# A change to a kernel

A Trainium2 kernel in Tile for eight cores. Each change is traced through the code before it is run; then its result is given, and at the end why.

## The inputs

From the reference program:

~~~python
D_MODEL = 1024
BATCH = 1
SEQ = 1024
DEPTH = 1
GRID_W = 64
CTX_LEN = 256
CHUNK = 64
EPS = 1e-6
NEG_BIG = -1e30
ML_HEADS = 4
ML_QK = D_MODEL // 8
ML_V = D_MODEL // 4
GLA_HEADS = 4
GLA_QK = D_MODEL // 8
GLA_V = D_MODEL // 4
GLA_RANK = 16
GLA_TAU = 16.0
CONV_K = 3
N_GROUPS = 4
EXPERTS_PER_GROUP = 4
N_EXPERTS = N_GROUPS * EXPERTS_PER_GROUP
TOP_K = 2
D_EXPERT = D_MODEL // 2
MOE_BLOCK = 128
ML_QK_W = ML_HEADS * ML_QK
ML_V_W = ML_HEADS * ML_V
GLA_QK_W = GLA_HEADS * GLA_QK
GLA_V_W = GLA_HEADS * GLA_V
IN_SIZES = (ML_QK_W, ML_QK_W, ML_V_W, ML_V_W, 4 * ML_HEADS,
            GLA_QK_W, GLA_QK_W, GLA_V_W, GLA_V_W, 2 * GLA_RANK,
            D_MODEL, D_MODEL)
IN_WIDTH = sum(IN_SIZES)
kernel_name = 'hybrid_mlstm_gla_hmoe_dit'
_drawn_inputs = setup_float32
def setup_float32(seed: int = 0) -> dict:
    key = jax.random.key(0)
    ks = jax.random.split(key, 26)
    def nrm(k, shape, scale):
        return jax.random.normal(k, shape, jnp.float32) * scale
    L = DEPTH
    d = D_MODEL
    inv = d ** -0.5
    gate_offset = jnp.array([0.0, 3.0], jnp.float32)[None, None, :, None]
    return {
        'x': nrm(ks[0], (BATCH, SEQ, d), 1.0),
        'c': nrm(ks[1], (BATCH, d), 1.0),
        'ctx': nrm(ks[2], (BATCH, CTX_LEN, d), 1.0),
        'c_ctx': nrm(ks[3], (d,), 1.0),
        'w_mod': nrm(ks[4], (L, d, 6 * d), 0.5 * inv),
        'b_mod': nrm(ks[5], (L, 6 * d), 0.01),
        'g_norm1': 1.0 + nrm(ks[6], (L, d), 0.1),
        'w_in': nrm(ks[7], (L, d, IN_WIDTH), inv),
        'ml_conv': nrm(ks[8], (L, CONV_K, CONV_K, 2 * ML_QK_W), 1.0 / CONV_K),
        'ml_conv_b': nrm(ks[9], (L, 2 * ML_QK_W), 0.01),
        'b_mgate': (nrm(ks[10], (L, 2, 2, ML_HEADS), 0.1) + gate_offset).reshape(L, 4 * ML_HEADS),
        'ml_norm': 1.0 + nrm(ks[11], (L, ML_V_W), 0.1),
        'gla_w2': nrm(ks[12], (L, 2, GLA_RANK, GLA_QK_W), GLA_RANK ** -0.5),
        'gla_b2': nrm(ks[13], (L, 2, GLA_QK_W), 0.01),
        'gla_norm': 1.0 + nrm(ks[14], (L, GLA_V_W), 0.1),
        'w_proj_m': nrm(ks[15], (L, ML_V_W, d), ML_V_W ** -0.5),
        'w_proj_g': nrm(ks[16], (L, GLA_V_W, d), GLA_V_W ** -0.5),
        'w_out': nrm(ks[17], (L, d, d), inv),
        'g_norm2': 1.0 + nrm(ks[18], (L, d), 0.1),
        'w_grp': nrm(ks[19], (L, d, N_GROUPS), inv),
        'b_grp': nrm(ks[20], (L, N_GROUPS), 0.01),
        'w_rexp': nrm(ks[21], (L, d, N_EXPERTS), inv),
        'b_rexp': nrm(ks[22], (L, N_EXPERTS), 0.01),
        'w_up': nrm(ks[23], (L, N_EXPERTS, d, 2 * D_EXPERT), inv),
        'w_down': nrm(ks[24], (L, N_EXPERTS, D_EXPERT, d), D_EXPERT ** -0.5),
        'g_final': 1.0 + nrm(ks[25], (d,), 0.1),
    }
def setup_float32(seed=0):
    import zlib
    import numpy as np
    out = dict(_drawn_inputs(seed))
    spreads = {}
    factors = {'ctx': 4.483,
     'c_ctx': 6.714,
     'b_mod': 4.567,
     'ml_conv_b': 23.532,
     'ml_norm': 4.913,
     'gla_w2': 2.827,
     'gla_b2': 27.295,
     'gla_norm': 4.153,
     'b_grp': 36.402,
     'b_rexp': 33.886}
    for name, (base, spread) in spreads.items():
        noise = np.random.default_rng([zlib.crc32(name.encode()), seed]).standard_normal(out[name].shape)
        drawn = base * np.exp(spread * noise) if base else spread * noise
        out[name] = __import__('jax').numpy.asarray(drawn.astype(out[name].dtype))
    for name, factor in factors.items():
        out[name] = (out[name] * factor).astype(out[name].dtype)
    return out
def setup_inputs():
    return {k: jnp.asarray(v).astype(jnp.bfloat16) for k, v in setup_float32(0).items()}
~~~

## The kernel

This version passes the check below. Parts that the changes do not touch are left out, as marked.

~~~python
import math
import concourse.bass as bass
from concourse import mybir
from concourse.kernels.custom_comms.mesh import tile_mesh_allgather_device
from concourse.kernels.custom_comms.operand import DstId, remote_transfer
from concourse.libnrt import PhysicalAddress, get_dma_mask_from_physical, logical_to_physical_core_id
F32 = mybir.dt.float32
BF = mybir.dt.bfloat16
ACT = mybir.ActivationFunctionType
ALU = mybir.AluOpType
AX = mybir.AxisListType
ds = bass.ds
GROUPS = [list(range(8))]
EPS = 1e-6
QSCALE = 128.0 ** -0.5
# ... lines 16 to 30 left out
def kernel(tc, ins, outs):
    nc = tc.nc
    V, S, G, T, Y = nc.vector, nc.scalar, nc.gpsimd, nc.tensor, nc.sync
# ... lines 34 to 45 left out
    with ExitStack() as es:
# ... lines 47 to 55 left out
        def pb(shape, dt=F32):
            return psB.tile(shape, dt, name="pb")
# ... lines 58 to 109 left out
        def late_loads():
            S.copy(out=wpm[0:1, 0, 0:1], in_=vsb[0:1, 4, 0:1])
            Y.dma_start(out=wpm[:], in_=ins["w_proj_m"][0].rearrange("(k p) n -> p k n", p=128))
            Y.dma_start(out=wr[:, :, 0:4], in_=ins["w_grp"][0].rearrange("(k p) n -> p k n", p=128))
            Y.dma_start(out=wr[:, :, 4:20], in_=ins["w_rexp"][0].rearrange("(k p) n -> p k n", p=128))
            Y.dma_start(out=br[:, 0:4], in_=ins["b_grp"][0:1, :].to_broadcast([128, 4]))
            Y.dma_start(out=br[:, 4:20], in_=ins["b_rexp"][0:1, :].to_broadcast([128, 16]))
            Y.dma_start(out=g2b[:], in_=ins["g_norm2"][0:1, :].to_broadcast([128, 1024]))
            Y.dma_start(out=gfb[:], in_=ins["g_final"][:].unsqueeze(0).to_broadcast([128, 1024]))
            Y.dma_start(out=ydram[:, :].rearrange("(p c) (a d) -> p (c a) d", p=128, d=256), in_=zrow[:].unsqueeze(1).to_broadcast([128, 32, 256]))
# ... lines 120 to 124 left out
        V.tensor_copy(out=idb[:], in_=idf[:])
# ... lines 126 to 145 left out
        pcols = pb([128, 64], BF)
        T.transpose(pcols[:, 0:60], rows[:, :], idb[0:60, 0:60])
        cols = cst.tile([128, 64], F32, name="cols")
        V.tensor_copy(out=cols[:, 0:60], in_=pcols[:, 0:60])
        cth = cst.tile([128, 16], F32, name="cth")
        S.activation(out=cth[:], in_=cols[:, 0:16], func=ACT.Tanh, scale=0.5)
        V.scalar_tensor_tensor(out=cth[:], in0=cth[:], scalar=1.0, in1=cols[:, 0:16], op0=ALU.add, op1=ALU.mult)
        cs = cst.tile([128, 2, 8], BF, name="cs")
        V.tensor_scalar(out=cs[:].rearrange("p a b -> p (a b)"), in0=cth[:], scalar1=0.5, scalar2=None, op0=ALU.mult)
# ... lines 155 to 159 left out
        V.scalar_tensor_tensor(out=xn[:], in0=xo[:], scalar=1.0, in1=xo[:], op0=ALU.mult, op1=ALU.mult, accum_out=ss[:, 0:1])
        V.scalar_tensor_tensor(out=cn[:], in0=xc[:], scalar=1.0, in1=xc[:], op0=ALU.mult, op1=ALU.mult, accum_out=ss[0:32, 1:2])
# ... lines 162 to 168 left out
        V.tensor_copy(out=hsend[:, :, 0:128], in_=pt[:])
# ... lines 170 to 172 left out
        V.tensor_copy(out=hsend[:, :, 128:160], in_=pt[:])
        hT0 = early.tile([128, 8, 8, 160], BF, name="hT0")
        tile_mesh_allgather_device(tc, hT0[:].rearrange("p r k t -> p r (k t)"), hsend[:].rearrange("p k t -> p (k t)"), "R p f -> S p R f", replica_groups=GROUPS, stream="h")
        def mod_part(wm, nv):
            pm = pb([128, 2, 2])
# ... lines 178 to 184 left out
        V.tensor_tensor(out=mine1[:], in0=pm[:], in1=bc(cols[:, 24:26], 2), op=ALU.add)
# ... lines 186 to 199 left out
        V.tensor_copy(out=W[0:1, 0, 256:257], in_=hT0[0:1, 0, 0, 0:1])
# ... lines 201 to 215 left out
        def mod2():
            for p in range(2):
                pm = mod_part(wmod2[:, p, :, :], 1)
                V.tensor_tensor(out=mine2[:, p, :], in0=pm[:, :, 0], in1=cols[:, 26 + 2 * p:28 + 2 * p], op=ALU.add)
# ... lines 220 to 241 left out
        def load_proj():
            Y.dma_start(out=wpg, in_=ins["w_proj_g"][0].rearrange("(k p) n -> p k n", p=128))
            Y.dma_start(out=wout, in_=ins["w_out"][0].rearrange("(k p) n -> p k n", p=128))
# ... lines 245 to 254 left out
        def fin_send(c, y):
            pt = pb([128, 2, 128], BF)
# ... lines 257 to 279 left out
        def mlstm():
            ar = tc.sbuf_pool(name="arm", bufs=1)
            aw = tc.sbuf_pool(name="armw", bufs=3)
            with ar as ar, aw as aw:
# ... lines 284 to 291 left out
                dgs = ar.tile([128, 18, 128], BF, name="dgs")
                for i in range(18):
                    V.tensor_scalar(out=dgs[:, i, :], in0=idb[:], scalar1=cols[:, 32 + i:33 + i], scalar2=None, op0=ALU.mult)
# ... lines 295 to 327 left out
                qk = ar.tile([128, 2, 1280], BF, name="qk")
                for j in range(2):
                    for si, (s0, sn) in enumerate(SEG):
# ... lines 331 to 333 left out
                        if si == 0:
                            for dx in range(3):
                                T.matmul(pt[:, 0:256], lhsT=dgs[:, j * 9 + 3 + dx, :], rhs=qkc[:, dx:dx + 256], start=(dx == 0), stop=(dx == 2))
                        else:
                            r0 = 8 * (si - 1)
                            for dy in range(3):
                                for dx in range(3):
                                    i = dy * 3 + dx
                                    T.matmul(pt[:].rearrange("p (r c) -> p r c", c=64), lhsT=dgs[:, j * 9 + i, :], rhs=qkx[j][:, r0 + dy:r0 + dy + 8, dx:dx + 64], start=(i == 0), stop=(i == 8))
                        S.activation(out=qk[:, j, s0:s0 + sn], in_=pt[:, 0:sn], func=ACT.Silu, bias=cols[:, 30 + j:31 + j])
                def vo(c):
                    pt = proj_vo(c)
                    if c >= 2:
                        tg = aw.tile([128, 256], BF, name="tg")
                        S.activation(out=tg[:], in_=pt[:, 256:512], func=ACT.Tanh, scale=0.5)
                        V.scalar_tensor_tensor(out=gate[:, c - 2, :], in0=tg[:], scalar=1.0, in1=nrh[:], op0=ALU.add, op1=ALU.mult)
                rev = ar.tile([128, 128], F32, name="rev")
                G.affine_select(out=rev[:], in_=onesf[:], pattern=[[1, 128]], compare_op=ALU.is_equal, fill=0.0, base=-127, channel_multiplier=1)
                colt = {nm: ar.tile([128, 2, 10], F32, name="col" + nm) for nm in ("g", "wu", "enm")}
                cbk = ar.tile([128, 2, 10], F32, name="cbk")
                cm = ar.tile([128, 2, 10], F32, name="cm")
                def token_order(dst, src):
                    V.tensor_copy(out=dst[:, 0:2], in_=src[:, 0:2][:, ::-1])
                    V.tensor_copy(out=dst[:, 2:10], in_=src[:, 2:10][:, ::-1])
                def columns(row, fwd, bwd):
                    pt = pb([128, 10, 33])
                    for c in range(10):
                        T.transpose(pt[:, c, :], row[:, c * 128:(c + 1) * 128], idf[0:33, 0:33])
                    V.tensor_copy(out=fwd, in_=pt[:, :, 0])
                    V.tensor_copy(out=bwd, in_=pt[:, :, 32])
                columns(g, colt["g"][:, 0, :], cbk[:, 0, :])
                prv = pb([128, 10])
                T.matmul(prv[:], lhsT=rev[:], rhs=cbk[:, 0, :], start=True, stop=True)
                token_order(colt["g"][:, 1, :], prv)
                ends = ar.tile([128, 2, 10], F32, name="ends")
                prev = ar.tile([128, 2, 10], F32, name="prev")
                dec = ar.tile([128, 2, 10], F32, name="dec")
                pes = [pb([128, 10]) for _ in range(2)]
                for d in range(2):
                    T.matmul(pes[d][:], lhsT=onesf[32 * d:32 * d + 1, :], rhs=M[32 * d:32 * d + 1, 127:1280:128], start=True, stop=True)
                pts = []
                for d in range(2):
                    for s0, sn in SEG[1:]:
                        pt = (pa if d else pc)([128, 512])
                        T.matmul(pt[:], lhsT=onesf[32 * d:32 * d + 1, :], rhs=(M[0:1, s0:s0 + sn] if d == 0 else bview(M, s0, sn)), start=True, stop=True)
                        pts.append(pt)
                V.tensor_copy(out=ends[:, 0, :], in_=pes[0][:])
                token_order(ends[:, 1, :], pes[1])
                V.tensor_copy(out=prev[:, 0, 1:10], in_=ends[:, 0, 0:9])
                V.tensor_copy(out=prev[:, 0, 0:1], in_=ends[:, 0, 0:1])
                V.tensor_copy(out=prev[:, 1, 0:9], in_=ends[:, 1, 1:10])
                V.tensor_copy(out=prev[:, 1, 9:10], in_=ends[:, 1, 0:1])
                V.tensor_copy(out=prev[:, 1, 1:2], in_=ends[:, 1, 1:2])
                V.tensor_tensor(out=dec[:], in0=prev[:], in1=ends[:], op=ALU.subtract)
                zero = ar.tile([128, 1], F32, name="zero")
                S.activation(out=zero[:], in_=qk[:, 1, 1279:1280], func=ACT.Copy, scale=0.0)
                lnq = ar.tile([128, 1], F32, name="lnq")
                S.activation(out=lnq[:], in_=qk[:, 1, 1279:1280], func=ACT.Copy, scale=0.0, bias=math.log(QSCALE))
                V.tensor_tensor(out=colt["wu"][:], in0=colt["g"][:], in1=ends[:], op=ALU.subtract)
                S.activation(out=colt["wu"][:], in_=colt["wu"][:], func=ACT.Exp, bias=zero[:])
                vo(0)
                vo(1)
                D = ar.tile([128, 2, 8, 128], BF, name="D")
                wq = ar.tile([128, 2, 8, 128], BF, name="wq")
                for d in range(2):
                    for hf in range(2):
                        ps3 = pts[2 * d + hf][:].rearrange("p (c t) -> p c t", t=128)
                        aD = aw.tile([128, 4, 128], F32, name="aD")
                        V.tensor_tensor(out=aD[:], in0=bc(colt["g"][:, d, 2 + 4 * hf:6 + 4 * hf], 128), in1=ps3, op=ALU.subtract)
                        sg_ = 1 if d == 0 else -1
                        G.affine_select(out=aD[:], in_=aD[:], pattern=[[0, 4], [sg_, 128]], compare_op=ALU.is_ge, fill=NEG, base=0, channel_multiplier=-sg_)
                        aW = aw.tile([128, 4, 128], F32, name="aW")
                        V.tensor_tensor(out=aW[:], in0=bc(prev[:, d, 2 + 4 * hf:6 + 4 * hf], 128), in1=ps3, op=ALU.subtract)
                        S.activation(out=D[:, d, 4 * hf:4 * hf + 4, :], in_=aD[:], func=ACT.Exp, bias=zero[:])
                        S.activation(out=wq[:, d, 4 * hf:4 * hf + 4, :], in_=aW[:], func=ACT.Exp, bias=lnq[:])
                    if d == 0:
                        vo(2)
                        vo(9)
                S.activation(out=dec[:], in_=dec[:], func=ACT.Exp, bias=zero[:])
                columns(M, cm[:, 0, :], cbk[:, 0, :])
                columns(Fc, cm[:, 1, :], cbk[:, 1, :])
                V.tensor_tensor(out=cbk[:, 0, :], in0=cbk[:, 0, :], in1=cbk[:, 1, :], op=ALU.add)
                V.tensor_tensor(out=colt["enm"][:, 0, :], in0=cm[:, 0, :], in1=cm[:, 1, :], op=ALU.add)
                prv = pb([128, 10])
                T.matmul(prv[:], lhsT=rev[:], rhs=cbk[:, 0, :], start=True, stop=True)
                token_order(colt["enm"][:, 1, :], prv)
                V.tensor_scalar(out=colt["enm"][:], in0=colt["enm"][:], scalar1=-88.0, scalar2=None, op0=ALU.max)
                S.activation(out=colt["enm"][:], in_=colt["enm"][:], func=ACT.Exp, scale=-1.0, bias=zero[:])
                kw = ar.tile([128, 2, 10, 128], BF, name="kw")
                for (c0, cn) in ((0, 2), (2, 8)):
                    pt = pb([128, 8, 128], BF)
                    for c in range(cn):
                        T.transpose(pt[:, c, :], qk[:, 1, (c0 + c) * 128:(c0 + c + 1) * 128], idb[:])
                    for d in range(2):
                        V.tensor_tensor(out=kw[:, d, c0:c0 + cn, :], in0=pt[:, 0:cn, :], in1=bc(colt["wu"][:, d, c0:c0 + cn], 128), op=ALU.mult)
                vo(3)
                vo(8)
# ... lines 431 to 445 stand in the diff
                vorder = [0, 1, 2, 9, 3, 8, 4, 7, 5, 6]
                rd = ar.tile([128, 2, 8], F32, name="rd")
                def dens(cs):
                    den = pb([128, 2, 8])
                    for c in cs:
                        for d in range(2):
                            T.matmul(den[:, d, c:c + 1], lhsT=P[:, d, c, :], rhs=vsb[:, 2 + c, 256:257], start=True, stop=False)
                            T.matmul(den[:, d, c:c + 1], lhsT=qw[:, d, c, :], rhs=Cb[:, d, c, 256:257], start=False, stop=True)
                    sl = slice(cs[0], cs[1] + 1, cs[1] - cs[0])
                    V.scalar_tensor_tensor(out=rd[:, :, sl], in0=den[:, :, sl], scalar=-1.0, in1=colt["enm"][:, :, 2 + cs[0]:3 + cs[1]:cs[1] - cs[0]], op0=ALU.mult, op1=ALU.max)
                    V.tensor_tensor(out=rd[:, :, sl], in0=rd[:, :, sl], in1=den[:, :, sl], op=ALU.max)
                    V.reciprocal(out=rd[:, :, sl], in_=rd[:, :, sl])
                def stage_h(c):
                    hs = aw.tile([128, 256], F32, name="hs", bufs=4)
                    nm = pa([128, 2, 256])
                    for d in range(2):
                        T.matmul(nm[:, d, :], lhsT=P[:, d, c, :], rhs=vsb[:, 2 + c, 0:256], start=True, stop=False)
                        T.matmul(nm[:, d, :], lhsT=qw[:, d, c, :], rhs=Cb[:, d, c, 0:256], start=False, stop=True)
# ... lines 464 to 479 stand in the diff
                        T.matmul(pt[:], lhsT=kw[:, d, j, :], rhs=vsb[:, j, 0:257], start=True, stop=True)
                        if i == 0:
                            V.tensor_copy(out=Cs[:, d, :], in_=pt[:])
                        else:
# ... lines 484 to 489 stand in the diff
                            pipe.step(c, stage_h(c))
                pipe.flush()
        def gla():
            ar = tc.sbuf_pool(name="garm", bufs=1)
            aw = tc.sbuf_pool(name="garmw", bufs=3)
            with ar as ar, aw as aw:
                nrm = ar.tile([128, 256], BF, name="gnrm")
                Y.dma_start(out=nrm[:], in_=ins["gla_norm"][0:1, ds(hd * 256, 256)].to_broadcast([128, 256]))
                w2p = ar.tile([32, 2, 128], BF, name="w2p")
                G.memset(w2p[:], 0.0)
                for d in range(2):
                    Y.dma_start(out=w2p[16 * d:16 * d + 16, d, :], in_=ins["gla_w2"][0, d][:, ds(hd * 128, 128)])
                Y.dma_start(out=W[:, :, 800:1312], in_=win[:, :, ds(hd * 512 + 6192, 512)])
                lrT = ar.tile([32, 1280], BF, name="lrT")
                for si, (s0, sn) in enumerate(SEG):
                    pt = proj_T(lambda k: W[:, k, 768:800], si)
                    S.copy(out=lrT[:, s0:s0 + sn], in_=pt[0:32, 0:sn])
                nrh = ar.tile([128, 256], BF, name="nrh")
                V.tensor_scalar(out=nrh[:], in0=nrm[:], scalar1=0.5, scalar2=None, op0=ALU.mult)
                ob = ar.tile([128, 128], BF, name="ob")
                G.memset(ob[:], 1.0)
                bdm = ar.tile([128, 4, 32], BF, name="bdm")
                G.affine_select(out=bdm[:], in_=ob[:].rearrange("p (a b) -> p a b", b=32), pattern=[[-32, 4], [0, 32]], compare_op=ALU.is_ge, fill=0.0, base=0, channel_multiplier=1)
                G.affine_select(out=bdm[:], in_=bdm[:], pattern=[[32, 4], [0, 32]], compare_op=ALU.is_ge, fill=0.0, base=31, channel_multiplier=-1)
                msk = ar.tile([128, 2, 128], BF, name="msk")
                bflat = bdm[:].rearrange("p a b -> p (a b)")
                G.affine_select(out=msk[:, 0, :], in_=bflat, pattern=[[1, 128]], compare_op=ALU.is_ge, fill=0.0, base=0, channel_multiplier=-1)
                G.affine_select(out=msk[:, 1, :], in_=bflat, pattern=[[-1, 128]], compare_op=ALU.is_ge, fill=0.0, base=0, channel_multiplier=1)
                rmask = ar.tile([128, 2, 4, 128], BF, name="rmask")
                G.memset(rmask[:], 1.0)
                G.memset(rmask[:, 0, :, 0:1], 0.0)
                G.memset(rmask[:, 1, :, 127:128], 0.0)
                qt = ar.tile([128, 2, 8, 128], BF, name="qt")
                qh = ar.tile([128, 2, 8, 128], BF, name="qh")
                kh = ar.tile([128, 2, 8, 128], BF, name="kh")
                qo = ar.tile([128, 2, 8, 128], BF, name="qo")
                kk = ar.tile([128, 2, 3, 8, 128], BF, name="kk")
                G.memset(kk[:], 0.0)
                G.memset(qo[:], 0.0)
                kn = ar.tile([128, 2, 10, 128], BF, name="kn")
                dec = ar.tile([128, 2, 10], F32, name="gdec")
                b = ar.tile([128, 1280], F32, name="gb")
                qkf = qkp[:].rearrange("p a b -> p (a b)")
                qs = qkf[:, 0:1024].rearrange("p (c t) -> p c t", t=128)
                ks = qkf[:, 1024:2304].rearrange("p (c t) -> p c t", t=128)
                I16 = 1.0 / 16
                mns, abs_ = [], []
                for d in range(2):
                    mn = aw.tile([128, 1280], F32, name="mn", tag="f", bufs=4)
                    ab = aw.tile([128, 1280], F32, name="ab", tag="f", bufs=4)
                    mns.append(mn)
                    abs_.append(ab)
                    for (s0, sn) in SEG:
                        pt = pa([128, 512])
                        T.matmul(pt[:, 0:sn], lhsT=w2p[:, d, :], rhs=lrT[:, s0:s0 + sn], start=True, stop=True)
                        S.activation(out=ab[:, s0:s0 + sn], in_=pt[:, 0:sn], func=ACT.Abs, bias=cols[:, 50 + d:51 + d])
                        V.tensor_scalar(out=mn[:, s0:s0 + sn], in0=pt[:, 0:sn], scalar1=cols[:, 50 + d:51 + d], scalar2=0.0, op0=ALU.add, op1=ALU.min)
                    S.activation(out=ab[:], in_=ab[:], func=ACT.Exp, scale=-1.0)
                onec = ar.tile([128, 1], F32, name="onec")
                S.activation(out=onec[:], in_=abs_[1][:, 0:1], func=ACT.Copy, scale=0.0, bias=1.0)
                for d in range(2):
                    S.activation(out=abs_[d][:], in_=abs_[d][:], func=ACT.Ln, bias=onec[:])
                for si in (1, 2):
                    pt = proj_T(lambda k: W[:, k, 0:128], si)
                    S.activation(out=qs[:, 4 * si - 4:4 * si, :], in_=pt[:].rearrange("p (c t) -> p c t", t=128), func=ACT.Copy, scale=QSCALE)
                for si, (s0, sn) in enumerate(SEG):
                    pt = proj_T(lambda k: W[:, k, 128:256], si)
                    S.copy(out=ks[:, s0 // 128:(s0 + sn) // 128, :], in_=pt[:, 0:sn].rearrange("p (c t) -> p c t", t=128))
                for c in range(10):
                    pt = proj_vo(c)
                    if c == 4:
                        late_loads()
                    if c == 8:
                        mod2()
                    if c >= 2:
                        tg = aw.tile([128, 256], BF, name="gtg")
                        S.activation(out=tg[:], in_=pt[:, 256:512], func=ACT.Tanh, scale=0.5)
                        V.scalar_tensor_tensor(out=tg[:], in0=tg[:], scalar=1.0, in1=pt[:, 256:512], op0=ALU.add, op1=ALU.mult)
                        G.tensor_tensor(out=gate[:, c - 2, :], in0=tg[:], in1=nrh[:], op=ALU.mult)
                for d in range(2):
# ... lines 570 to 590 left out
                    for (c0, cn) in ((0, 2), (2, 8)):
                        pt = pb([128, 8, 128], BF)
# ... lines 593 to 628 left out
                def scores(c):
# ... lines 630 to 632 left out
                    so = pb([128, 128])
# ... lines 634 to 656 left out
                for i in range(9):
# ... lines 658 to 667 left out
                    if i < 4:
# ... lines 669 to 671 left out
                        if i == 3:
                            load_proj()
# ... lines 674 to 686 left out
        inc = cca.remote_dma_broadcast_einops(rcv[:], pay[:], remote_sem=cca.sems[0], rearrange="R P S F -> S P R F")
# ... lines 688 to 699 left out
        V.tensor_copy(out=wup[0:1, :, 0, :].rearrange("p g (s c) -> p g s c", s=2)[:, :, :, 0], in_=rcvm[0:1, 0, 0:8].rearrange("p (g s) -> p g s", s=2))
        wdn = post.tile([128, 4, 2, 1024], BF, name="wdn")
        V.tensor_copy(out=wdn[0:1, :, 0, 0], in_=rcvm[0:1, 0, 0:4])
# ... lines 703 to 711 left out
        HALF = [slice(n * 512, (n + 1) * 512) for n in range(2)]
        def transpose_half(src, dst, n):
            pt = pb([128, 4, 128], BF)
# ... lines 715 to 718 left out
        V.tensor_copy(out=ev2b[:], in_=ev2[:])
# ... lines 720 to 731 left out
        V.scalar_tensor_tensor(out=A2c[:], in0=ev2[:, 0:4, 2:4], scalar=1.0, in1=cols[:, 52:60].rearrange("p (r b) -> p r b", b=2), op0=ALU.add, op1=ALU.mult)
        wrA = post.tile([128, 8, 20], BF, name="wrA")
        V.tensor_tensor(out=wrA[:], in0=wr[:], in1=bc(A2c[:].rearrange("p r b -> p (r b)"), 20), op=ALU.mult)
# ... lines 735 to 777 left out
        plb = pb([128, 20])
# ... lines 779 to 781 left out
        V.tensor_tensor(out=lgb[:], in0=plb[:], in1=br[:], op=ALU.add)
# ... lines 783 to 788 left out
        V.tensor_tensor(out=st2[:, 2:3], in0=st2[:, 0:1], in1=st2[:, 1:2], op=ALU.add)
        V.tensor_scalar(out=st2[:, 2:3], in0=st2[:, 2:3], scalar1=1.0 / 1024, scalar2=EPS, op0=ALU.mult, op1=ALU.add)
# ... lines 791 to 798 left out
        plg = pb([128, 20])
# ... lines 800 to 802 left out
        V.scalar_tensor_tensor(out=lg[:], in0=plg[:], scalar=st2[:, 3:4], in1=lgb[:], op0=ALU.mult, op1=ALU.add)
# ... lines 804 to 808 left out
        V.tensor_reduce(out=gm, in_=lg[:, 0:4], axis=AX.X, op=ALU.max)
        V.tensor_scalar(out=eg, in0=lg[:, 0:4], scalar1=gm, scalar2=None, op0=ALU.subtract)
        ohg = rt[:, 8:12]
        V.scalar_tensor_tensor(out=ohg, in0=lg[:, 0:4], scalar=gm, in1=desc4[:, 0:4], op0=ALU.is_equal, op1=ALU.mult)
        S.activation(out=eg, in_=eg, func=ACT.Exp, accum_out=gs)
        V.tensor_reduce(out=rt[:, 2:3], in_=ohg, axis=AX.X, op=ALU.max)
        off = rt[:, 12:16]
        V.tensor_scalar(out=off, in0=ohg, scalar1=rt[:, 2:3], scalar2=NEG, op0=ALU.not_equal, op1=ALU.mult)
        le = rt[:, 16:32]
        V.tensor_tensor(out=le.rearrange("p (g e) -> p g e", e=4), in0=lg[:, 4:20].rearrange("p (g e) -> p g e", e=4), in1=bc(off, 4), op=ALU.add)
# ... lines 819 to 826 left out
        V.scalar_tensor_tensor(out=le2, in0=oh1, scalar=-2e30, in1=le, op0=ALU.mult, op1=ALU.add)
        V.tensor_reduce(out=m2, in_=le2, axis=AX.X, op=ALU.max)
        V.tensor_tensor(out=rt[:, 36:37], in0=m2, in1=m1, op=ALU.subtract)
        S.activation(out=rt[:, 37:38], in_=rt[:, 36:37], func=ACT.Exp)
        V.scalar_tensor_tensor(out=oh2, in0=le2, scalar=m2, in1=desc4[:], op0=ALU.is_equal, op1=ALU.mult)
        V.tensor_reduce(out=rt[:, 35:36], in_=oh2, axis=AX.X, op=ALU.max)
        V.scalar_tensor_tensor(out=rt[:, 38:39], in0=rt[:, 37:38], scalar=1.0, in1=gs, op0=ALU.add, op1=ALU.mult)
        V.reciprocal(out=rt[:, 39:40], in_=rt[:, 38:39])
        wts = rt[:, 96:112]
        V.tensor_scalar(out=oh2, in0=oh2, scalar1=rt[:, 35:36], scalar2=rt[:, 37:38], op0=ALU.is_equal, op1=ALU.mult)
        V.tensor_tensor(out=wts, in0=oh1, in1=oh2, op=ALU.add)
        V.tensor_scalar(out=wts16[:], in0=wts, scalar1=rt[:, 39:40], scalar2=None, op0=ALU.mult)
# ... lines 839 to 848 left out
        V.tensor_scalar(out=mkb[:].rearrange("p g c -> p c g"), in0=wsel, scalar1=0.0, scalar2=None, op0=ALU.is_gt)
        prk = pb([128, 36])
# ... lines 851 to 854 left out
        ptot = pb([128, 4])
# ... lines 856 to 858 left out
        V.tensor_reduce(out=wsum[:], in_=wsel, axis=AX.X, op=ALU.add)
        pre = post.tile([128, 4, 8], F32, name="pre")
        V.scalar_tensor_tensor(out=pre[:], in0=mkb[:], scalar=8192.0, in1=rank, op0=ALU.mult, op1=ALU.add)
# ... lines 862 to 864 left out
        V.tensor_reduce(out=pri[:], in_=pre[:].rearrange("p g c -> p c g"), axis=AX.X, op=ALU.max)
        nbt = post.tile([128, 4, 8], F32, name="nbt")
        V.tensor_copy(out=pre1, in_=pri[:])
        V.tensor_tensor(out=nbt[:], in0=bc(ptot[:], 8), in1=thr[:].unsqueeze(1).to_broadcast([128, 4, 8]), op=ALU.is_gt)
        slo = post.tile([128, 8], I32, name="slo")
        V.tensor_single_scalar(out=slo[:], in_=pri[:], scalar=127, op=ALU.bitwise_and)
        V.tensor_copy(out=slot, in_=slo[:])
# ... lines 872 to 878 left out
        V.tensor_tensor(out=stm[:], in0=mkb[:], in1=bc(cum[:, 0:32:8], 8), op=ALU.mult)
        V.tensor_tensor(out=qst, in0=pre1, in1=slot, op=ALU.subtract)
        V.tensor_reduce(out=bst, in_=stm[:].rearrange("p g c -> p c g"), axis=AX.X, op=ALU.add)
        for c in (2, 3):
            slot_oh(c)
        V.scalar_tensor_tensor(out=blk, in0=bst, scalar=128.0, in1=qst, op0=ALU.mult, op1=ALU.add)
        ohb = post.tile([128, 8, 4, NB], BF, name="ohb")
        slot_oh(4)
        V.tensor_tensor(out=ohb[:, :, 3, :], in0=iob128[:, 0:NB].unsqueeze(1).to_broadcast([128, 8, NB]), in1=bc(blk, NB), op=ALU.is_equal)
        S.activation(out=ohb[:, :, 0, :], in_=ohb[:, :, 3, :], func=ACT.Copy, scale=iop[:])
        slot_oh(5)
        V.tensor_tensor(out=ohb[:, :, 1, :], in0=ohb[:, :, 3, :], in1=bc(iob[:, 0:8], NB), op=ALU.mult)
        V.tensor_tensor(out=ohb[:, :, 2, :], in0=ohb[:, :, 3, :], in1=bc(wsum[:], NB), op=ALU.mult)
        plist = pb([128, 4, NB])
# ... lines 893 to 899 left out
        V.tensor_copy(out=lst[:, 0, :], in_=plist[:, 0, :])
        V.scalar_tensor_tensor(out=idx0[:], in0=plist[:, 1, :], scalar=128.0, in1=lst[:, 0, :], op0=ALU.mult, op1=ALU.add)
        keep_warm(9, ohb[:].rearrange("p c a b -> p (c a b)")[:, 0:128])
        V.scalar_tensor_tensor(out=lst[:, 1, :], in0=plist[:, 1, :], scalar=128.0, in1=lst[:, 0, :], op0=ALU.mult, op1=ALU.add)
        V.tensor_scalar(out=lst[:, 0, :], in0=plist[:, 3, :], scalar1=-4096.0, scalar2=4096.0, op0=ALU.mult, op1=ALU.add)
# ... lines 905 to 922 left out
        def blk_in(xg):
            xgT = wk.tile([128, 8, 128], BF, name="xgT")
            pt = pb([128, 8, 128], BF)
# ... lines 926 to 940 left out
        def blk_act(ac):
            pt2 = pb([128, 2, 128], BF)
# ... lines 943 to 1039 left out
~~~

## The check

Each version is built for the chip and then run in the instruction-level simulator with its race detector on. The run must end, and the outputs must be finite and agree with the reference within bounds. A version can fail by a data race, a semaphore race, a deadlock, NaN or inf, wrong values, a read of memory that it has not written, or a refusal by the build. The simulator fills memory that was never written with NaN and refuses most reads of bytes that still belong to an earlier tile. Tile gives a tile its slot at its first write; tiles of one tag take their slots in the order in which the code first writes them, while other ready work may be reordered; a deadlock over slots is found when the kernel is built.

## Change 1, to the kernel above

~~~diff
--- before.py
+++ after.py
@@ -431,15 +431,6 @@
                 qw = wq
                 for d in range(2):
                     V.tensor_tensor(out=qw[:, d, :, :], in0=qk[:, 0, 256:1280].rearrange("p (c t) -> p c t", t=128), in1=wq[:, d, :, :], op=ALU.mult)
-                P = dgs[:].rearrange("p a b -> p (a b)")[:, 0:2048].rearrange("p (d c t) -> p d c t", d=2, c=8)
-                for h_ in range(2):
-                    sp = pb([128, 4, 128])
-                    for i in range(4):
-                        c = 4 * h_ + i
-                        cs_ = slice((2 + c) * 128, (3 + c) * 128)
-                        T.matmul(sp[:, i, :], lhsT=qk[:, 1, cs_], rhs=qk[:, 0, cs_], start=True, stop=True)
-                    for d in range(2):
-                        V.scalar_tensor_tensor(out=P[:, d, 4 * h_:4 * h_ + 4, :], in0=sp[:], scalar=QSCALE, in1=D[:, d, 4 * h_:4 * h_ + 4, :], op0=ALU.mult, op1=ALU.mult)
                 Cb = ar.tile([128, 2, 8, 257], BF, name="Cb")
                 orders = [list(range(10)), [1, 0] + list(range(9, 1, -1))]
                 Cs = ar.tile([128, 2, 257], F32, name="Cs")
@@ -464,16 +455,18 @@
                     S.activation(out=hs[:], in_=nm[:, 0, :], func=ACT.Copy, scale=rd[:, 0, c:c + 1])
                     V.scalar_tensor_tensor(out=hs[:], in0=nm[:, 1, :], scalar=rd[:, 1, c:c + 1], in1=hs[:], op0=ALU.mult, op1=ALU.add)
                     return hs[:]
+                P = dgs[:].rearrange("p a b -> p (a b)")[:, 0:2048].rearrange("p (d c t) -> p d c t", d=2, c=8)
                 pipe = OutPipe(aw)
                 for i in range(9):
-                    if i < 2:
-                        vo(vorder[2 * i + 6])
-                        vo(vorder[2 * i + 7])
                     if i == 2:
-                        late_loads()
-                    if i == 3:
-                        mod2()
-                        load_proj()
+                        for h_ in range(2):
+                            sp = pb([128, 4, 128])
+                            for i in range(4):
+                                c = 4 * h_ + i
+                                cs_ = slice((2 + c) * 128, (3 + c) * 128)
+                                T.matmul(sp[:, i, :], lhsT=qk[:, 1, cs_], rhs=qk[:, 0, cs_], start=True, stop=True)
+                            for d in range(2):
+                                V.scalar_tensor_tensor(out=P[:, d, 4 * h_:4 * h_ + 4, :], in0=sp[:], scalar=QSCALE, in1=D[:, d, 4 * h_:4 * h_ + 4, :], op0=ALU.mult, op1=ALU.mult)
                     for d in range(2):
                         j, nx = orders[d][i], orders[d][i + 1]
                         pt = pc([128, 257])
@@ -484,6 +477,14 @@
                             V.scalar_tensor_tensor(out=Cs[:, d, :], in0=Cs[:, d, :], scalar=dec[:, d, j:j + 1], in1=pt[:], op0=ALU.mult, op1=ALU.add)
                         if nx >= 2:
                             (G.tensor_copy if d else S.copy)(out=Cb[:, d, nx - 2, :], in_=Cs[:, d, :])
+                    if 2 <= i < 4:
+                        vo(vorder[2 * i + 2])
+                        vo(vorder[2 * i + 3])
+                    if i == 2:
+                        late_loads()
+                    if i == 3:
+                        mod2()
+                        load_proj()
                     if i in READY:
                         dens(READY[i])
                         for c in READY[i]:
~~~

### Trace

1. The diff, hunk by hunk.
 - Hunk 1 removes the score block that fills `P` (a view of `dgs`), using tag `pb`, `qk`, `D` and PSUM tiles of [128,4,128] F32, which is 2048 bytes, one bank.
 - Hunk 2a puts the `P` view before `pipe`, and puts the score block inside `for i in range(9)` under `if i == 2:`, with its own `for i in range(4)`.
 - Hunk 2b removes the early `vo` calls for trips 0 and 1, and the `late_loads`, `mod2` and `load_proj` calls at the top of the trip.
 - Hunk 3 puts these after the state update: `vo(vorder[2 * i + 2])` and `vo(vorder[2 * i + 3])` for `2 <= i < 4`, then `late_loads()` at 2, then `mod2()` and `load_proj()` at 3. It touches, among others, `vsb`, `gate`, `wpm`, `wr`, `br`, `g2b`, `gfb`, `ydram`, `mine2`, `wpg` and `wout`.

2. Is the `P` alias still safe in its new place? `dgs` is 18*128 = 2304 columns and the view takes 2048. The conv matmuls that read `lhsT=dgs[:, j * 9 + i, :]` are written before the trip loop, so the later `P` writes are ordered after them by Tile's tracking. The first readers, `dens` and `stage_h`, are called under `if i in READY`, whose table is not printed. For chunk c the forward state arrives at trip c+1 and the backward state at trip 8-c, so a pair cannot be complete before trip 5. The writes at trip 2 precede that.

3. Are the moved operands legal? `sp` is fp32 PSUM written by the TensorEngine at 128 columns per matmul, inside one bank. The `V.scalar_tensor_tensor` takes one tensor from PSUM and one from SBUF and writes SBUF. The Trainium skill's PSUM page allows VectorE one PSUM tensor input, so this holds. The groups in the bank are each one matmul with `start=True, stop=True`, at disjoint columns, so nothing accumulates across them.

4. Does the later `vo` schedule, as the indices read on paper, still precede the state update? `vorder = [0, 1, 2, 9, 3, 8, 4, 7, 5, 6]`. Printed calls before the loop are `vo(0)`, `vo(1)`, `vo(2)`, `vo(9)`, `vo(3)`, `vo(8)`. The state update reads `vsb[:, j, 0:257]` with `orders[0]` = 0..9 and `orders[1]` = 1,0,9,8,7,6,5,4,3,2. Trip 0 needs 0 and 1, trip 1 needs 1 and 0, trip 2 needs 2 and 9, trip 3 needs 3 and 8. All of these exist. Trip 4 needs 4 and 7, meant to come from `vo(vorder[6])` and `vo(vorder[7])` at trip 2. Trip 5 needs 5 and 6, meant to come at trip 3. With i equal to the trip number the plan closes.

5. Is i the trip number there? The moved block runs `for i in range(4)` in the same function body, `mlstm`, as `for i in range(9)`. Python has one local i, so after the inner loops i is 3. Trip by trip:
 - Trips 0 and 1: the block is skipped. j = 0 and 1, then 1 and 0. Trip 1 writes `Cb[:, 0, 0]` (nx = 2) and `Cb[:, 1, 7]` (nx = 9).
 - Trip 2: the block fills all of `P` correctly, since `c = 4 * h_ + i` uses the inner value. Then i is 3, so j = 3, nx = 4 forward and j = 8, nx = 7 backward. `2 <= i < 4` holds and the calls are `vo(vorder[8])` = `vo(5)` and `vo(vorder[9])` = `vo(6)`. `if i == 2` is false, so `late_loads()` is skipped. `mod2()` and `load_proj()` run.
 - Trip 3: the range gives i = 3 afresh. j is again 3 and 8, `vo(5)` and `vo(6)` run a second time, and so do `mod2()` and `load_proj()`.
 - Trip 4: j = 4 and 7. No call in this trip's `vo` condition.
 - Trip 8: j = 8, nx = 9 and j = 3, nx = 2, unaffected.

6. What is missing after this? `vo(4)` and `vo(7)` never run in `mlstm`. The body of `proj_vo` is left out, but its chunk argument and the reads `vsb[:, j, 0:257]` leave only these calls, among the printed lines of `mlstm`, to supply the V columns of chunk j. At trip 4 `T.matmul(pt[:], lhsT=kw[:, d, j, :], rhs=vsb[:, j, 0:257], start=True, stop=True)` reads `vsb[:, 4, :]` and `vsb[:, 7, :]`. Their V columns have no writer on this path. `gla` does loop over all ten chunks, but it is a separate function whose `W`, `gate` and late loads repeat those of `mlstm`, so it appears to be the alternative head on other cores; the dispatch is left out.

7. Other holes from the same shadowing. `Cb[:, 0, 1]` was due at trip 2 with nx = 3 and `Cb[:, 1, 6]` with nx = 8. No other trip reaches those nx values. `Cb` is a fresh tile of `ar` with no printed clear, and `stage_h(1)` and `stage_h(6)` take it as `rhs=Cb[:, d, c, 0:256]`, provided READY names those chunks. This hole depends on nothing about `gla` or `proj_vo`. `gate[:, 2, :]` and `gate[:, 5, :]` also lack their writer.

8. What follows from the skipped `late_loads()`? `wr` feeds `V.tensor_tensor(out=wrA[:], in0=wr[:], ...)` and `br` feeds `lgb`. On a core that takes `mlstm` only, neither is loaded, and `ydram` is not zeroed. These reads come later than trip 4.

9. Do the repeated calls race? The second `vo(5)`, `vo(6)` and `load_proj()` write tracked tiles, so Tile orders them as overwrites. If `wpg` shares bytes with `W`, the second `vo` pair would take projection weights as input; that definition is left out. `Cs` also applies chunks 3 and 8 twice and skips 2 and 9, which is a finite fault alone.

10. Weighing. The change is meant as a reordering and the schedule in step 4 would have held, but the reused i drops trip 2's work on every schedule. Wrong state values arise first, at trip 2, yet they raise nothing by themselves. The first thing the machine can object to is the trip-4 matmul reading unwritten `vsb` chunks 4 and 7, followed by `Cb` and the late-loaded weights. A read of never-written memory is the forecast; the same bytes, filled with NaN, could instead be reported as NaN. No deadlock or race is indicated.

Verdict before the run: it reads memory that it has not written, or goes out of bounds (chance of passing: 2 in 100).

### Result

The version read memory that it had not written, or went out of bounds.

~~~text
concourse.bass_interp.WorkerFailure: Worker process crashed during simulation: 1 (exit code 1), 2 (exit code 1), 3 (exit code 1), 4 (exit code 1)
Worker 1 raised RuntimeError: Attempt to read data for sbuf tensor vsb_292 (id: 49) accessed memory that's partially uninitialized
(The other workers' errors are in this exception's `raised`, and on stderr.)
~~~

## Trying a fix

Step 5 found this fault, with its effect in step 6: `vsb_292` is the `vsb` that `rhs=vsb[:, j, 0:257]` reads, likely in chunks 4 and 7. The repair must keep the trip number, so the inner score loop takes a name of its own.

~~~diff
--- before.py
+++ after.py
@@ -462,8 +462,8 @@
                         for h_ in range(2):
                             sp = pb([128, 4, 128])
-                            for i in range(4):
-                                c = 4 * h_ + i
+                            for q_ in range(4):
+                                c = 4 * h_ + q_
                                 cs_ = slice((2 + c) * 128, (3 + c) * 128)
-                                T.matmul(sp[:, i, :], lhsT=qk[:, 1, cs_], rhs=qk[:, 0, cs_], start=True, stop=True)
+                                T.matmul(sp[:, q_, :], lhsT=qk[:, 1, cs_], rhs=qk[:, 0, cs_], start=True, stop=True)
                             for d in range(2):
                                 V.scalar_tensor_tensor(out=P[:, d, 4 * h_:4 * h_ + 4, :], in0=sp[:], scalar=QSCALE, in1=D[:, d, 4 * h_:4 * h_ + 4, :], op0=ALU.mult, op1=ALU.mult)
~~~

With i intact, trip 2 updates the state from chunks 2 and 9, calls vo(4) and vo(7), then late_loads(); trip 3 calls vo(5) and vo(6), then mod2() and load_proj(). Each V chunk precedes its first read, and every slice of Cb and gate gets its writer. The `pb` tiles are the same in number and order but the score block's two come later, and the loads start later among the left-out lines. Both risks look small, since each tile is used up soon. Chance of passing: 92 in 100.

The patched version passed the check.

The run confirms that the renamed index cures the fault: the trip number survives the score block, and the check passes; the patched version was not run on a chip. It adds no order and gives up nothing of the change. Moving the score block ahead of the loop over trips would also cure it, but would take back that part of the change. The moved `vo` calls and loads were not tested apart from the moved block.

## Why change 1 failed

The rule is Python's scoping, read from the code: a function has one local `i`, and an inner `for` leaves its last value there for the rest of the outer body. The outer range sets it afresh only at the next trip. Before the change the score block stood ahead of `for i in range(9)`, which set `i` anew before any trip used it, so the shared name did no harm.

A chip would take whatever the unwritten bytes held as V. Its states would also skip chunk 2 forward and chunk 9 backward, so its results would be harmed.

The trace in hindsight. The forecast before the first run was right. Step 5 decided the case by carrying i = 3 out of the inner loop, and step 6 followed it to the read at trip 4. The bound in step 2 holds on recount: the later of trips c+1 and 8-c is trip 5 for c = 3 and for c = 4, and later for every other chunk. Step 6 guessed at the dispatch between `mlstm` and `gla`, and step 8 spoke only of a core that takes `mlstm` alone; the failure of workers 1 to 4 neither needs nor proves the exact split. The holes in `Cb`, `gate`, `Cs` and the late loads share the same cause and are gone from the patched version; their separate effects were not run.

To carry over. When a block with its own loop is moved inside another loop of the same Python function, check that it does not rebind the outer index, and rerun the rest of that trip with the value the inner loop leaves behind.
